# A change to a kernel

A Trainium2 kernel in raw Bass. Each change is traced through the code before it is run; then its result is given, and at the end why.

## The inputs

From the reference program:

~~~python
D_MODEL = 1024
BATCH = 1
SEQ = 1024
DEPTH = 1
CHUNK = 64
MIX_WIDTH = D_MODEL
ATTN_WIDTH = MIX_WIDTH // 2
SSM_WIDTH = MIX_WIDTH - ATTN_WIDTH
HEAD_DIM = 64
N_HEADS = ATTN_WIDTH // HEAD_DIM
Q_BLOCK = 128
SSM_GROUP = 16
N_SSM_GROUPS = SSM_WIDTH // SSM_GROUP
SSM_STATE = 64
DT_MIN = 1e-3
DT_MAX = 1e-1
IN_WIDTH = 3 * ATTN_WIDTH + N_HEADS + SSM_WIDTH
N_EXPERTS = 32
TOP_K = 4
D_FF = D_MODEL
SWIGLU_LIMIT = 7.0
SWIGLU_ALPHA = 1.702
MOE_BLOCK = 128
PLE_DIM = 256
NORM_EPS = 1e-5
kernel_name = "hymba_s5_fox_moe_ple_encoder"
~~~

The reference program's inputs, by name, type and shape:

~~~text
x: float32 [1, 1024, 1024]
p: float32 [1, 1, 1024, 256]
norm_mix_g: float32 [1, 1024]
w_in: float32 [1, 1024, 2056]
b_f: float32 [1, 8]
lam_re: float32 [1, 32, 64]
lam_im: float32 [1, 32, 64]
log_dt: float32 [1, 32]
b_re: float32 [1, 32, 64, 16]
b_im: float32 [1, 32, 64, 16]
c_re: float32 [1, 32, 16, 64]
c_im: float32 [1, 32, 16, 64]
d_skip: float32 [1, 512]
w_glu: float32 [1, 512, 512]
b_glu: float32 [1, 512]
attn_out_g: float32 [1, 512]
ssm_out_g: float32 [1, 512]
w_out: float32 [1, 1024, 1024]
norm_ffn_g: float32 [1, 1024]
w_router: float32 [1, 1024, 32]
b_router: float32 [1, 32]
w_gu: float32 [1, 32, 1024, 2048]
b_gu: float32 [1, 32, 2048]
w_dn: float32 [1, 32, 1024, 1024]
b_dn: float32 [1, 32, 1024]
norm_ple_g: float32 [1, 1024]
w_ple_gate: float32 [1, 1024, 1024]
w_ple_proj: float32 [1, 256, 1024]
norm_final_g: float32 [1024]
~~~

## The kernel

This version passes the check below. Parts that the changes do not touch are left out, as marked.

~~~python
from contextlib import ExitStack
import math
import numpy as np
import concourse.bass as bass
from concourse import mybir
ALU = mybir.AluOpType
ACT = mybir.ActivationFunctionType
F32 = mybir.dt.float32
BF16 = mybir.dt.bfloat16
I32 = mybir.dt.int32
U32 = mybir.dt.uint32
AX_X = mybir.AxisListType.X
AX_XY = mybir.AxisListType.XY
P = 128
D = 1024
T = 1024
KT = D // P
HEADS, DH = 8, 64
QT = T // P
CH = 8
NCH = T // CH
SSW = 512
SC = 16
NG = SSW // SC
GP = NG // 2
NB = 4
GB = GP // NB
E = 32
TOPK = 4
W = 256
FT = 8
WIDTHS = (96, 108, 112, 120, 128, 232, 64, 200, 192, 168, 144, 136)
WMAX = max(WIDTHS)
SPLITS = -(-T // WMAX)
def runs_of(kind):
    last = [c for c in range(len(WIDTHS)) if c + 1 == len(WIDTHS) or kind(WIDTHS[c + 1]) != kind(WIDTHS[c])]
    return [(kind(WIDTHS[c]), c) for c in last]
TURNED = (112, 120, 128, 108) + tuple(w for w in WIDTHS if w > P)
def store_kind(w):
    return ("groups" if w <= 96 else "turned" if w in TURNED else "rows", -(-w // 32))
def turn_kind(w):
    return -(-w // 32) if w in TURNED else 0
GR = 32
ND = 4
DQ = D // ND
NGR = -(-WIDTHS[0] // GR)
NW = len(WIDTHS)
MAXPASS = E + (T * TOPK - E) // WMAX + NW - 1
ROWS = T * TOPK
EPS = 1e-5
FAR = 1e30
O_GMIX, O_GSSM, O_BGLU = 0, 8, 12
O_LR, O_LI, O_LDT = 16, 32, 48
O_BR, O_BI, O_CR, O_CI = 64, 320, 576, 832
O_GATT = 1088
O_GFFN = 1092
N_SMALL = 1100
O_ID, O_TRI, O_IOTA, O_PIDX, O_TID, O_QD, O_MA = 0, 128, 256, 384, 385, 393, 394
N_CONST = 522
PROJ = ([("u", t) for t in range(8)] + [("v", t) for t in range(8)] + [("f", n) for n in range(2)]
        + [("k", m, n) for m in range(4) for n in range(2)] + [("q", m, n) for m in range(4) for n in range(2)])
PIECES = [(k, b) for b in range(NB) for k in ("prep", "state", "out")]
PIECE_AFTER = {}
OUT_BANK = [0] * (NB - 1) + [6]
_n = 0
for _i, _u in enumerate(PROJ):
    if _u[0] in "vkq":
        _n += 1
        if _n % 2 == 0:
            PIECE_AFTER[_i] = PIECES[_n // 2 - 1]
WO_BANK = [0, 2, 4] + [2 * (w % 2) for w in range(3, 16)]
TILES = [(p, i) for p in range(HEADS // 2) for i in (0, 7, 1, 6, 2, 5, 3, 4)]
NT = len(TILES)
AHEAD = 3
UNITS = [sum(1 + (i >= 4) for _, i in TILES[:s]) for s in range(NT + 1)]
def turn_groups(i):
    return [(0, 0), (1, 0)] if i < 4 else [(0, 0), (0, 1), (1, 1), (1, 0)]
def build(nc, x_cm, x_tm, pT, small, consts, b_f, d_skipT, b_router, gains, w_in, w_glu, w_out,
          w_router, w_router_q, w_gu, w_dn, b_exp, b_gu, b_dn, w_ple_gate, w_ple_proj, out, hs, ys, cum):
    with ExitStack() as ctx:
        sem = {}
        def S(name):
            if name not in sem:
                sem[name] = ctx.enter_context(nc.semaphore(name))
            return sem[name]
        base = (nc.sbuf_base + 127) // 128 * 128
        R_Q = base
        R_H = R_Q + 32768
        R_K = R_H + 32768
        R_V = R_K + 32768
        R_PT = R_V + 16640
        R_U = R_PT + 18432
        R_S = R_U + 16384
        R_C = R_S + 48640
        cursor = [R_C]
        def at(name, shape, dt, offset):
            return nc.alloc_sbuf_tensor_at(name, shape, dt, offset=offset)
        def sb(name, shape, dt=F32):
            size = int(np.prod(shape[1:])) * (2 if dt == BF16 else 4)
            t = at(name, shape, dt, cursor[0])
            cursor[0] += (size + 31) // 32 * 32
            return t
        ps = ctx.enter_context(nc.psum_tensor("ps", [P, 8, 512], F32))
        cst = sb("cst", [P, O_MA])
        par = sb("par", [P, N_SMALL])
        ident = cst[:, O_ID:O_ID + P]
        tri = cst[:, O_TRI:O_TRI + P]
        iota32 = cst[:, O_IOTA:O_IOTA + 32]
# ... lines 109 to 155 left out
        kA = at("kA", [P, HEADS // 2, T], F32, R_K)
        vA = at("vA", [P, QT, 512], F32, R_V)
        cumb = at("cumb", [P, 2, 2, T], F32, R_K + 16384)
        sc01 = at("sc01", [P, 2, 2, T], F32, R_Q)
        sc23 = at("sc23", [P, 2, 2, T], F32, R_H + 16384)
        probT = at("probT", [P, 2, 2, QT, P], F32, R_PT)
        attnT = at("attnT", [P, 4, T], F32, R_H)
        u = at("u", [P, NG, CH, SC], F32, R_U)
# ... lines 164 to 223 left out
        CW = (NW * 33 * 4 + 31) // 32 * 32
# ... lines 225 to 232 left out
        cbase = at("cbase", [P, NW, 33], F32, R_S + 24768)
        assert 5 * CW <= 8192 and 24768 + CW <= 26912 and 46080 + CW <= 48192
        slf = at("slf", [P, 32], F32, o); o += 128
        fold = at("fold", [P, 3, 32], F32, R_S + 48192)
# ... lines 237 to 239 left out
        before = at("before", [1, 32], F32, R_V + 33920)
# ... lines 241 to 278 left out
        assert o <= R_C
        def scores_of(s):
            return sc01[:, s % 2] if s % 4 < 2 else sc23[:, s % 2]
        def quarter_rows(t, a_):
            return hs[ND * P * t:ND * P * t + ND * P, :].rearrange("(r j a) d -> a j r d", r=4, a=ND)[a_]
        def turn_32(v, dst, src):
            return v.transpose(dst.rearrange("p c (r j) -> p r c j", r=4), src.rearrange("p (r c i) -> p r c i", r=4, i=32))
        block = ctx.enter_context(nc.Block())
        @block.sync
        def _(sp):
# ... lines 289 to 299 left out
            def toeplitz(b):
                sp.wait_ge(S("kd_ready"), b + 1)
                for t in range(CH):
                    sp.dma_start(toep[SC * t:SC * t + SC, :, SC * t:P], ksb[:, :, 0:P - SC * t]).then_inc(S("tp_ld"), 16)
# ... lines 304 to 308 left out
            def cum_rows(p):
                sp.dma_start(cumb[:, p % 2, :, :], cum[2 * p:2 * p + 2, :].unsqueeze(0).to_broadcast([P, 2, T])).then_inc(S(f"cb_ld{p % 2}"), 16)
# ... lines 311 to 314 left out
            cum_rows(1)
            sp.wait_ge(S("sy_mm"), NB)
            sp.dma_start(wglu[:, :, :], w_glu).then_inc(S("glu_ld"), 16)
            for p in (2, 3):
                sp.wait_ge(S("low_ready"), 2 * UNITS[8 * (p - 1)])
                cum_rows(p)
            sp.wait_ge(S("gel_out"), 8)
            for r in range(4):
                for a_ in range(4):
                    sp.dma_start(gx[32 * a_:32 * a_ + 32, r, :, :], gtm[32 * r:32 * r + 32, a_, :, :]).then_inc(S("gx_ld"), 16)
            sp.wait_ge(S("tr_mm"), 2 * UNITS[NT])
            sp.dma_start(x1[:, :, :], x_tm).then_inc(S("out_ld"), 16)
            sp.dma_start(gffn[:, :], gains[:, 0:D]).then_inc(S("glu_ld"), 16)
# ... lines 328 to 343 left out
            def gu_chunk(e, f):
                sp.dma_start(wg[:, f], w_gu[bass.ds(e, 1), f].rearrange("o p k g m -> (o p) k g m")).then_inc(S(f"in_ld{f}"), 16)
# ... lines 346 to 356 left out
            def wait_at(name, value):
                sp.wait_ge(S(name), value)
                sp.sem_inc(S("passed"), 1)
            def table(b):
                e = sp.value_load(passrow[0:1, bass.ds(4 * b, 1)], min_val=0, max_val=E - 1)
                return e
            def dn_chunk(e, j):
                sp.dma_start(wd[:, 2 * j:2 * j + 2], w_dn[bass.ds(e, 1), j].rearrange("o p f m -> (o p) f m")).then_inc(S(f"dn_ld{j}"), 16)
# ... lines 365 to 392 left out
        def _(pool):
            g = nc.gpsimd
            chain = [0]
            def link(ins):
                chain[0] += 1
                ins.then_inc(S("pool_chain"), 1)
                pool.wait_ge(S("pool_chain"), chain[0])
# ... lines 400 to 417 left out
            def bc(a, n):
                return a.unsqueeze(2).to_broadcast([P, GB, n, SC])
            def bt(a, n):
                return a.unsqueeze(3).to_broadcast([P, GB, n, SC])
            pool.wait_ge(S("coef_ready"), 1)
            for b in range(NB):
# ... lines 424 to 465 left out
                pool.wait_ge(S("xi_ready"), b + 1)
            pool.wait_ge(S("sy_evac"), NB)
            gel_f = gel[:, :, :, :].rearrange("p g t c -> p (g t c)")
            u_f = u[:, :, :, :].rearrange("p g t c -> p (g t c)")
            def gelu_in(q):
                c = slice(512 * q, 512 * q + 512)
                link(g.tensor_tensor(gel_f[:, c], u_f[:, c], u_f[:, c], ALU.mult))
                link(g.tensor_scalar(gel_f[:, c], gel_f[:, c], 0.044715, 1.0, ALU.mult, ALU.add))
                g.tensor_tensor(gel_f[:, c], gel_f[:, c], u_f[:, c], ALU.mult).then_inc(S("gel_in"), 1)
            def gelu_out(q):
                c = slice(512 * q, 512 * q + 512)
                gs = slice(4 * q, 4 * q + 4)
                pool.wait_ge(S("gel_th"), q + 1)
                link(g.tensor_scalar(gel_f[:, c], gel_f[:, c], 1.0, 0.5, ALU.add, ALU.mult))
                g.tensor_tensor(gtm[:, q // 2, :, 64 * (q % 2):64 * (q % 2) + 64].rearrange("p t (g c) -> p g t c", c=SC), gel[:, gs, :, :], u[:, gs, :, :], ALU.mult).then_inc(S("gel_out"), 1)
            def head_squares(p):
                pool.wait_ge(S("at_evac"), 8 * p + 8)
                for n in range(2):
                    c = slice(512 * n, 512 * n + 512)
# ... lines 485 to 496 left out
            for s in range(NT):
                _, i = TILES[s]
                pool.wait_ge(S("rd_ready"), s + 1)
                for a_ in range(2):
                    rows = scores_of(s)[:, a_, 0:(i + 1) * P]
                    g.tensor_scalar(rows, rows, rden[:, s % 4, a_:a_ + 1], 1.0, ALU.mult, ALU.mult).then_inc(S("pn_ready"), 1)
                if s % 2 == 0 and s < 16:
                    gelu_in(s // 2)
                if 17 <= s < 25:
                    gelu_out(s - 17)
                if s >= 11 and s % 8 == 3:
                    head_squares(s // 8 - 1)
            head_squares(3)
            def gather(half, rows, groups=4):
                for r in range(groups):
                    g.indirect_dma_start(xg[:, half, DQ * r:DQ * r + DQ], None, hs[:, :], bass.IndirectOffsetOnAxis(ap=rows[:, r, half:half + 1], axis=0)
                                         ).then_inc(S(f"rows{half}_ld"), 16)
# ... lines 514 to 530 left out
            def wait_at(name, value):
                pool.wait_ge(S(name), value)
                pool.sem_inc(S("passed"), 1)
            def gather_pass(b, ahead):
                n_then = pool.value_load(passrow[0:1, bass.ds(4 * b + 4 * ahead + 2, 1)], min_val=0, max_val=W)
                wait_at("xt_evac", b + ahead)
                g.tensor_copy(rowc[:, :, :], rowq[:, :, bass.ds(2 * b + 2 * ahead, 2)]).then_inc(S("rowc_ready"), 1)
                wait_at("rowc_ready", b + ahead)
                gather(0, rowc)
                with pool.If(n_then > P):
                    gather(1, rowc)
                with pool.Else():
                    for r in range(4):
                        pool.dma_start(xg[32 * r:32 * r + 32, 1, 0:32], b_router[32 * r:32 * r + 32, :]).then_inc(S("rows1_ld"), 16)
# ... lines 545 to 583 left out
        def _(act):
# ... lines 585 to 594 left out
            def piece(kind, b):
                if kind == "prep":
                    act.wait_ge(S("ut_mm"), b + 1)
                    a.activation(ugT[:, :, :], ps[:, 0:2, :].rearrange("p b (s j) -> p (b s) j", j=NCH), ACT.Copy).then_inc(S("ut_evac"), 1)
                    act.wait_ge(S("bt_mm"), b + 1)
                    a.activation(bm_r[:, :, :], ps[:, 6, :].rearrange("p (s j) -> p s j", j=P), ACT.Copy)
                    a.activation(bm_i[:, :, :], ps[:, 7, :].rearrange("p (s j) -> p s j", j=P), ACT.Copy).then_inc(S("bt_evac"), 1)
                    act.wait_ge(S("kk_mm"), b + 1)
                    for gp in range(GB):
                        ins = a.activation(ksb[:, 2 * gp:2 * gp + 2, :], ps[32 * gp:32 * gp + SC, 0:2, 0:P], ACT.Copy)
                    ins.then_inc(S("k_evac"), 1)
                if kind == "out":
                    act.wait_ge(S("sy_mm"), b + 1)
                    for s in range(2):
                        g0 = 2 * b * GB
                        ins = a.activation(u[:, g0 + s:g0 + 2 * GB:2].rearrange("p g t c -> p g (t c)"), ps[:, OUT_BANK[b] + s, :].rearrange("p (g n) -> p g n", g=GB), ACT.Copy)
                    ins.then_inc(S("sy_evac"), 1)
            def s5_angles():
                act.wait_ge(S("par_ld"), 16)
                act.wait_ge(S("small_ld"), 80)
                a.activation(cf[:, 0, :], par[:, O_LDT:O_LDT + GP], ACT.Exp).then_inc(S("angle_step"), 1)
                act.wait_ge(S("angle_step"), 2)
                a.activation(cf[:, 2, :], cf[:, 1, :], ACT.Exp)
                a.activation(cf[:, 3, :], cf[:, 1, :], ACT.Exp, scale=float(CH))
                a.activation(cf[:, 6, :], cf[:, 4, :], ACT.Sin)
                a.activation(cf[:, 7, :], cf[:, 5, :], ACT.Sin).then_inc(S("angle_step"), 1)
            for i, un in enumerate(PROJ):
# ... lines 622 to 629 left out
                        s5_angles()
                elif un[0] == "v":
                    a.activation(vA[:, un[1], :], ps[:, bank, :], ACT.Copy,
                                 scale=rtok[:, 8 + un[1]:9 + un[1]]).then_inc(S("pj_evac"), 1)
                elif un[0] == "f":
                    if un[1] == 1:
                        act.wait_ge(S("lf_in"), 1)
                        a.activation(azf[:, :], azf[:, :], ACT.Exp, scale=-1.0).then_inc(S("act_chain"), 1)
                        act.wait_ge(S("act_chain"), 1)
                        a.activation(azf[:, :], azf[:, :], ACT.Ln, bias=1.0).then_inc(S("lf_out"), 1)
                if i in PIECE_AFTER and i < len(PROJ) - 1:
                    piece(*PIECE_AFTER[i])
            def exp(s):
                _, i = TILES[s]
                for a_ in range(2):
                    act.wait_ge(S("low_ready"), 2 * UNITS[s + 1] - 1 + a_)
                    rows = scores_of(s)[:, a_, 0:(i + 1) * P]
                    a.activation(rows, rows, ACT.Exp, bias=low[:, s % 4, a_:a_ + 1], scale=-1.0,
                                 accum_out=den[:, s % 4, a_:a_ + 1]).then_inc(S("exp_done"), 1)
            def turned_first(s):
                _, i = TILES[s]
                if s >= 2:
                    act.wait_ge(S("pv_mm"), s - 1)
                for j, (a_, c) in enumerate(turn_groups(i)):
                    if j % 2 == 0:
                        n = min(4, i + 1 - 4 * c)
                        act.wait_ge(S("tr_mm"), 2 * UNITS[s] + j + 1)
                        a.activation(probT[:, s % 2, a_, 4 * c:4 * c + n, :], ps[:, 4, 0:n * P].rearrange("p (k q) -> p k q", q=P),
                                     ACT.Copy).then_inc(S("ta_evac"), 1)
            exp(0)
            piece("out", NB - 1)
            for s in range(1, AHEAD):
                exp(s)
            for s in range(NT):
                turned_first(s)
                if s + AHEAD < NT:
                    exp(s + AHEAD)
                if s % 2 == 0 and 2 <= s < 18:
                    q = s // 2 - 1
                    act.wait_ge(S("gel_in"), q + 1)
                    c = gel[:, 4 * q:4 * q + 4, :, :].rearrange("p g t c -> p (g t c)")
                    a.activation(c, c, ACT.Tanh, scale=math.sqrt(2 / math.pi)).then_inc(S("gel_th"), 1)
            for n in range(8):
                co, hf = n // 2, n % 2
                act.wait_ge(S("gl_mm"), n + 1)
                a.activation(sgl[:, n % 2, :], ps[:, 4 + n % 2, :], ACT.Sigmoid, bias=par[:, O_BGLU + co:O_BGLU + co + 1]).then_inc(S("gl_sig"), 1)
                act.wait_ge(S("gl_out"), n + 1)
                a.activation(sqs[:, co, hf * 512:hf * 512 + 512], osg[:, n % 2, :], ACT.Square)
                a.activation(ssmT[:, co, hf * 512:hf * 512 + 512], osg[:, n % 2, :], ACT.Copy,
                             scale=par[:, O_GSSM + co:O_GSSM + co + 1]).then_inc(S("ssm_ready"), 1)
            act.wait_ge(S("sm_ready"), 1)
            a.activation(rss[:, :], rss[:, :], ACT.Sqrt).then_inc(S("sd_ready"), 1)
            def ffn_norm(t):
                act.wait_ge(S("x1_ready"), t + 1)
                a.activation(hn[:, t, :], x1[:, t, :], ACT.Square, accum_out=ssum[:, t:t + 1]).then_inc(S("row_sq"), 1)
                act.wait_ge(S("row_ms"), t + 1)
                a.activation(ssum[:, t:t + 1], ssum[:, t:t + 1], ACT.Sqrt).then_inc(S("row_sd"), 1)
# ... lines 687 to 700 left out
            a.activation(ssum[:, 7:8], ssum[:, 7:8], ACT.Sqrt).then_inc(S("row_sd"), 1)
            a.activation(selq[:, :, :, :], ident.rearrange("p (r j) -> p r j", r=4).unsqueeze(2).to_broadcast([P, 4, ND, 32]), ACT.Copy).then_inc(S("selq_ready"), 1)
            act.wait_ge(S("top_ready"), 1)
            a.activation(ex4[:, :, :], ex4[:, :, :], ACT.Exp).then_inc(S("ge_ready"), 1)
# ... lines 705 to 707 left out
            act.wait_ge(S("hs_st"), 16 * 6)
            def gates_in(half, part):
                t = 4 * half + part
                for k in range(TOPK):
                    ins = a.activation(gsp[:, k, t, :], oh[:, t, k, :], ACT.Copy, scale=gates[:, t, k:k + 1])
                if part == 3:
                    ins.then_inc(S("gs_ready"), 1)
            def gates_turned(half):
                act.wait_ge(S("cnt_mm"), 3 + half)
                a.activation(gdT[:, half, :], ps[:, 7, half * P:half * P + P], ACT.Copy).then_inc(S("ht_evac"), 1)
            def bias_out(r):
                for j in range(4):
                    act.wait_ge(S("wo_mm"), 17 + 4 * r + j)
                    a.activation(x1[:, 4 * (r // 2) + j, 512 * (r % 2):512 * (r % 2) + 512], ps[:, 2 + j, :], ACT.Copy).then_inc(S("wo_evac"), 1)
            def tokens_in(q):
                act.wait_ge(S("hot_ready"), q + 1)
                for t in (2 * q, 2 * q + 1):
                    c = ohc[:, TOPK * t:TOPK * t + TOPK, :].rearrange("p k c -> p (k c)")
                    a.activation(c, c, ACT.Copy, scale=tid[:, t:t + 1]).then_inc(S("tok_ready"), 1)
            for part in range(4):
                gates_in(0, part)
            gates_turned(0)
            gates_in(1, 0)
            act.wait_ge(S("hs_st"), 16 * 8)
            bias_out(0)
            for part in range(1, 4):
                gates_in(1, part)
            gates_turned(1)
            for q in range(4):
# ... lines 737 to 739 left out
            def y_out(b, n):
                act.wait_ge(S("y_free"), b + 1)
                act.wait_ge(S("dn_mm"), b * 4 + 4)
                ins = a.activation(yb[:, 0, 0:512], ps[:, 2, :], ACT.Copy)
                if n > 512:
                    ins = a.activation(yb[:, 0, 512:n], ps[:, 3, 0:n - 512], ACT.Copy)
                ins.then_inc(S("y_evac"), 1)
# ... lines 747 to 758 left out
            def ple_norm(t):
                act.wait_ge(S("x2_ready"), t + 1)
                a.activation(sqj[:, :], x1[:, t, :], ACT.Square, accum_out=ssum[:, t:t + 1]).then_inc(S("row_sq"), 1)
                act.wait_ge(S("row_ms"), t + 9)
                a.activation(ssum[:, t:t + 1], ssum[:, t:t + 1], ACT.Sqrt).then_inc(S("row_sd"), 1)
            def gate_in(t):
                act.wait_ge(S("nt_mm"), t + 1)
                a.activation(xnT[:, t % 2, :, :].rearrange("p k j -> p (k j)"), ps[:, 0:2, :].rearrange("p b n -> p (b n)"),
                             ACT.Copy).then_inc(S("nt_evac"), 1)
            def ple_gate(t, n):
                act.wait_ge(S("pg_mm"), 2 * t + n + 1)
                if t:
                    act.wait_ge(S("x3_half"), 2 * t + n - 1)
                a.activation(sgp[:, n * 512:n * 512 + 512], ps[:, 2 + n, :], ACT.Sigmoid).then_inc(S("pg_sig"), 1)
            def fin_norm(t):
                a.activation(sdj[:, :], ones[:, 0:1], ACT.Sqrt)
                if t < 7:
                    act.wait_ge(S("x3_half"), 2 * t + 2)
                    a.activation(sqj[:, :], x1[:, t, :], ACT.Square, accum_out=rstd[:, t:t + 1]).then_inc(S("zs_ready"), 1)
                else:
                    act.wait_ge(S("x3_half"), 2 * t + 1)
                    a.activation(sqj[:, 0:512], x1[:, t, 0:512], ACT.Square, accum_out=rstd[:, 0:1]).then_inc(S("zs_ready"), 1)
                    act.wait_ge(S("x3_half"), 2 * t + 2)
                    a.activation(sqj[:, 512:D], x1[:, t, 512:D], ACT.Square, accum_out=rstd[:, t:t + 1]).then_inc(S("zs_ready"), 1)
                act.wait_ge(S("zm_ready"), t + 1)
                a.activation(rstd[:, t:t + 1], rstd[:, t:t + 1], ACT.Sqrt).then_inc(S("zd_ready"), 1)
# ... lines 785 to 800 left out
        def _(dve):
            v = nc.vector
            chain = [0]
            def link(ins):
                chain[0] += 1
                ins.then_inc(S("dve_chain"), 1)
                dve.wait_ge(S("dve_chain"), chain[0])
            v.memset(ones[:, :], 1.0).then_inc(S("ones_ready"), 1)
            lr, li = par[:, O_LR:O_LR + GP], par[:, O_LI:O_LI + GP]
            C = lambda i: cf[:, i, :]
# ... lines 811 to 832 left out
            def cmul(o_r, o_i, a_r, a_i, b_r, b_i, x, y):
                v.tensor_tensor(x, a_r, b_r, ALU.mult)
                link(v.tensor_tensor(y, a_i, b_i, ALU.mult))
                link(v.tensor_tensor(o_r, x, y, ALU.subtract))
                v.tensor_tensor(x, a_r, b_i, ALU.mult)
                link(v.tensor_tensor(y, a_i, b_r, ALU.mult))
                link(v.tensor_tensor(o_i, x, y, ALU.add))
# ... lines 840 to 948 left out
            dve.wait_ge(S("small_ld"), 80)
            v.tensor_copy(ident_b[:, :], ident)
            dve.wait_ge(S("par_ld"), 16)
            dve.wait_ge(S("small_ld"), 80)
# ... lines 953 to 958 left out
            for i, un in enumerate(PROJ):
# ... lines 960 to 985 left out
                if i in PIECE_AFTER:
                    kind, b = PIECE_AFTER[i]
                    if kind == "state":
                        batch_scan(b)
                    if kind == "out" and b + 1 < NB:
                        batch_coef(b + 1)
            def row_low(s):
                p, i = TILES[s]
                if s >= 4:
                    dve.wait_ge(S("tr_mm"), 2 * UNITS[s - 3])
                for c in range(1 + (i >= 4)):
                    un = UNITS[s] + c
                    w = min(512, (i + 1) * P - 512 * c)
                    dve.wait_ge(S("s_mm"), un + 1)
                    for a_ in range(2):
                        lo = low[:, s % 4, a_:a_ + 1]
                        if c:
                            dve.wait_ge(S("low_ready"), 2 * un - 1 + a_)
                        v.tensor_tensor_reduce(scores_of(s)[:, a_, 512 * c:512 * c + w], ps[:, 2 * (un % 2) + a_, 0:w],
                                               cumb[:, p % 2, a_, 512 * c:512 * c + w], 1.0, lo if c else 3e38,
                                               ALU.add, ALU.min, lo).then_inc(S("low_ready"), 1)
            def recip(s):
                dve.wait_ge(S("exp_done"), 2 * s + 2)
                v.reciprocal(rden[:, s % 4, :], den[:, s % 4, :]).then_inc(S("rd_ready"), 1)
            def turned_second(s):
                _, i = TILES[s]
                if s >= 2:
                    dve.wait_ge(S("pv_mm"), s - 1)
                for j, (a_, c) in enumerate(turn_groups(i)):
                    if j % 2:
                        n = min(4, i + 1 - 4 * c)
                        dve.wait_ge(S("tr_mm"), 2 * UNITS[s] + j + 1)
                        v.tensor_copy(probT[:, s % 2, a_, 4 * c:4 * c + n, :],
                                      ps[:, 5, 0:n * P].rearrange("p (k q) -> p k q", q=P)).then_inc(S("tb_evac"), 1)
            def heads_out(s):
                p, i = TILES[s]
                dve.wait_ge(S("pv_mm"), s + 1)
                v.tensor_copy(attnT[:, p, :].rearrange("p (t j) -> p j t", j=NCH)[:, 16 * i:16 * i + 16, :],
                              ps[:, 6 + s % 2, 0:P].rearrange("p (j t) -> p j t", t=CH)).then_inc(S("at_evac"), 1)
            dve.wait_ge(S("c_st"), 16)
            dve.wait_ge(S("pj_evac"), len(PROJ))
            dve.wait_ge(S("cb_ld0"), 16)
            for s in range(AHEAD):
                row_low(s)
            recip(0)
            row_low(AHEAD)
            recip(1)
            for s in range(NT):
                if s + 2 < NT:
                    recip(s + 2)
                if s and s + AHEAD < NT:
                    if (s + AHEAD) % 8 == 0:
                        p = (s + AHEAD) // 8
                        dve.wait_ge(S(f"cb_ld{p % 2}"), 16 * (p // 2) + 16)
                    row_low(s + AHEAD)
                turned_second(s)
                if s >= 1:
                    heads_out(s - 1)
                if s >= NT - AHEAD:
                    if s == NT - AHEAD:
                        dve.wait_ge(S("gx_ld"), 256)
                    for r in ((0, 1), (2,), (3,))[s - NT + AHEAD]:
                        v.transpose(gT[:, :, :].rearrange("p c (t r j) -> p r t c j", r=4, j=32)[:, r],
                                    gx[:, r, :, :].rearrange("p t (c i) -> p t c i", i=32)).then_inc(S("gt_evac"), 1)
            heads_out(NT - 1)
            def add_squares(n):
                co, hf = n // 2, n % 2
                dve.wait_ge(S("ssm_ready"), n + 1)
                if n >= 4:
                    dve.wait_ge(S("sqs_ready"), n - 3)
                half = sqs[:, 0, hf * 512:hf * 512 + 512]
                v.tensor_tensor(half, half, sqs[:, co, hf * 512:hf * 512 + 512], ALU.add).then_inc(S("sqs_ready"), 1)
            for n in range(8):
                co, hf = n // 2, n % 2
                dve.wait_ge(S("gl_sig"), n + 1)
                if n >= 2:
                    dve.wait_ge(S("ssm_ready"), n - 1)
                v.tensor_tensor(osg[:, n % 2, :], gT[:, co, hf * 512:hf * 512 + 512], sgl[:, n % 2, :], ALU.mult).then_inc(S("gl_out"), 1)
                if n >= 3:
                    add_squares(n - 1)
# ... lines 1066 to 1070 left out
            def resid_attn(t, n):
                w = 2 * t + n
                xx = x1[:, t, n * 512:n * 512 + 512]
                dve.wait_ge(S("wa_mm"), w + 1)
                link(v.scalar_tensor_tensor(xx, ps[:, WO_BANK[w], :], rss[:, 8 + t:9 + t], xx, ALU.mult, ALU.add))
            def resid_ssm(t, n):
                w = 2 * t + n
                xx = x1[:, t, n * 512:n * 512 + 512]
                dve.wait_ge(S("wo_mm"), w + 1)
                v.scalar_tensor_tensor(xx, ps[:, WO_BANK[w] + 1, :], rss[:, t:t + 1], xx, ALU.mult, ALU.add).then_inc(S("wo_evac"), 1)
            def resid(t, n):
                resid_attn(t, n)
                resid_ssm(t, n)
            def norm_rows(t):
                dve.wait_ge(S("wo_evac"), 2 * t + 2)
                v.nop().then_inc(S("x1_ready"), 1)
                dve.wait_ge(S("row_sq"), t + 1)
                v.tensor_scalar(ssum[:, t:t + 1], ssum[:, t:t + 1], 1.0 / D, EPS, ALU.mult, ALU.add).then_inc(S("row_ms"), 1)
                dve.wait_ge(S("row_sd"), t + 1)
                link(v.reciprocal(rstd[:, t:t + 1], ssum[:, t:t + 1]))
                v.scalar_tensor_tensor(hn[:, t, :], x1[:, t, :], rstd[:, t:t + 1], gffn[:, :], ALU.mult, ALU.mult).then_inc(S("hn_ready"), 1)
            def logit_parts(t):
                dve.wait_ge(S("rt_mm"), t + 1)
                v.tensor_copy(lgp[:, t % 2, :], ps[:, 6 + t % 2, 0:P]).then_inc(S("part_evac"), 1)
# ... lines 1095 to 1118 left out
            def router_turn(t):
                dve.wait_ge(S(f"quart_ld{t % 2}"), 64 * (t // 2) + 64)
                if t >= 2:
                    dve.wait_ge(S("rt_mm"), t - 1)
                turn_32(v, h2T[:, t % 2, :, :], hq[:, t % 2, :]).then_inc(S("ht_evac"), 1)
            link(v.tensor_reduce(fold[:, 0, :], ident.rearrange("p (j e) -> p e j", j=4), AX_X, ALU.add))
            link(v.tensor_copy(fold[:, 1:3, :], fold[:, 0:1, :].to_broadcast([P, 2, 32])))
            link(v.tensor_tensor(wr[:, :, :], wr[:, :, :], par[:, O_GFFN:O_GFFN + KT].unsqueeze(2).to_broadcast([P, KT, 32]), ALU.mult))
# ... lines 1127 to 1159 left out
            R = lambda i: rt[:, i, :]
            RW = R(3)
# ... lines 1162 to 1188 left out
            link(v.tensor_tensor(cbase[:, :, 0:32], cmask[:, :, 0:32], cnum[:, :, 0:32], ALU.mult))
            v.tensor_copy(first[:, :], before[:, 31:32]).then_inc(S("first_ready"), 1)
            link(v.tensor_reduce(R(4), cbase[:, :, 0:32].rearrange("p c e -> p e c"), AX_X, ALU.add))
            link(v.tensor_tensor(cin[:, :, 0:32], cmask[:, :, 0:32], cwid[:, :, 0:32], ALU.mult))
# ... lines 1193 to 1236 left out
            def turn_in(half):
                return v.transpose(xT[:, :, P * half:P * half + P].rearrange("p c (r j) -> p r c j", r=4),
                                   xg[:, half, :].rearrange("p (r c i) -> p r c i", r=4, i=32))
# ... lines 1240 to 1255 left out
                def glu_out(f):
                    dve.wait_ge(S("sig_ready"), b * FT + f + 1)
                    v.tensor_tensor(tb[:, f % 2, :], gb[:, f % 2, :], sg[:, f % 2, :], ALU.mult).then_inc(S("tb_ready"), 1)
                    dve.wait_ge(S("tb_ready"), b * FT + f + 1)
                    v.scalar_tensor_tensor(actT[:, f, :], ub[:, f % 2, :], -6.0, tb[:, f % 2, :],
                                           ALU.max, ALU.mult).then_inc(S("act_ready"), 1)
# ... lines 1262 to 1339 left out
        def _(pe):
            m = nc.tensor
            pe.wait_ge(S("ones_ready"), 1)
            def keep_busy(n):
                for _ in range(n):
                    m.matmul(ps[:, 7, 384:512], ones[:, :], ones[:, :], start=True, stop=True, skip_group_check=True)
            keep_busy(16)
            def piece(kind, b):
                if kind == "prep":
                    if b == 0:
                        pe.wait_ge(S("par_ld"), 16)
                        pe.wait_ge(S("small_ld"), 80)
                        pe.wait_ge(S("pj_evac"), 8)
                        pe.wait_ge(S("rtok_ready"), 1)
                    else:
                        pe.wait_ge(S("sy_evac"), b)
                    for s in range(2 * GB):
                        g = 2 * GB * b + s
                        ins = m.transpose(ps[:, s // 4, (s % 4) * P:(s % 4) * P + P], u[:, g, :, :].rearrange("p t c -> p (t c)"), ident)
                    ins.then_inc(S("ut_mm"), 1)
                    pe.wait_ge(S("coef_r"), b + 1)
                    pe.wait_ge(S("coef_i"), b + 1)
                    for s in range(GB):
                        m.transpose(ps[:, 6, s * P:s * P + P], ba_r[:, s, :, :].rearrange("p t c -> p (t c)"), ident)
                        ins = m.transpose(ps[:, 7, s * P:s * P + P], ba_i[:, s, :, :].rearrange("p t c -> p (t c)"), ident)
                    ins.then_inc(S("bt_mm"), 1)
                    pe.wait_ge(S("ut_evac"), b + 1)
                    for part, (o_b, ca) in enumerate(((O_BR, ca_r), (O_BI, ca_i))):
                        for gp in range(GB):
                            col = GB * b + gp
                            for hf in (0, 64):
                                ins = m.matmul(ps[32 * gp:32 * gp + SC, hf // 64, 0:P], par[hf:hf + 64, o_b + col * SC:o_b + col * SC + SC],
                                               ca[hf:hf + 64, gp, 0:CH, :], start=(part == 0), stop=(part == 1), skip_group_check=True)
                    ins.then_inc(S("kk_mm"), 1)
                elif kind == "state":
                    pe.wait_ge(S("bt_evac"), b + 1)
                    for bank, bm in ((6, bm_r), (7, bm_i)):
                        for s in range(2 * GB):
                            gp, hf = s // 2, 64 * (s % 2)
                            ins = m.matmul(ps[hf:hf + 64, bank, gp * P:gp * P + P], bm[:, gp, hf:hf + 64], ugT[:, s, :], start=True, stop=True)
                    ins.then_inc(S("z_mm"), 1)
                else:
                    pe.wait_ge(S("k_evac"), b + 1)
                    pe.wait_ge(S("tp_ld"), 16 * CH * (b + 1))
                    for s in range(2 * GB):
                        m.matmul(ps[:, OUT_BANK[b] + s % 2, (s // 2) * P:(s // 2) * P + P], ugT[:, s, :], toep[:, s, :],
                                 start=(s < 2), stop=False, skip_group_check=True)
                    pe.wait_ge(S("xr_ready"), b + 1)
                    pe.wait_ge(S("xi_ready"), b + 1)
                    for xs, ca in ((xs_r, ca_r), (xs_i, ca_i)):
                        for s in range(2 * GB):
                            gp, hf = s // 2, 64 * (s % 2)
                            ins = m.matmul(ps[:, OUT_BANK[b] + s % 2, gp * P:gp * P + P], xs[hf:hf + 64, gp, :], ca[hf:hf + 64, gp, 1:CH + 1, :],
                                           start=False, stop=(xs is xs_i), skip_group_check=True)
                    ins.then_inc(S("sy_mm"), 1)
            def u_step(t, k):
                return m.matmul(ps[:, 2 + t, :], hT[:, k, t:T:CH], w_u[:, k, :], start=(k == 0), stop=(k == KT - 1))
            for k in range(KT // 2 + 1):
                pe.wait_ge(S("h_ready"), k + 1)
# ... lines 1399 to 1405 left out
            for t in range(4):
# ... lines 1407 to 1409 left out
                if t == 1:
                    pe.wait_ge(S("ms_ready"), 1)
                    pe.wait_ge(S("small_ld"), 80)
                    for c in range(16):
                        toks = rbc[:, c:T:CH] if c < 8 else rbc[:, (c - 8) * P:(c - 7) * P]
                        ins = m.transpose(ps[:, (0, 1, 6, 7)[c // 4], (c % 4) * P:(c % 4) * P + P], toks, ident)
                    ins.then_inc(S("rtok_mm"), 1)
            for i, un in enumerate(PROJ):
# ... lines 1418 to 1439 left out
                        ins = m.matmul(ps[:, bank, :], w_[:, k, un[1] * P:un[1] * P + P], hT[:, k, 512 * un[2]:512 * un[2] + 512],
                                       start=(k == 0), stop=(k == KT - 1))
                ins.then_inc(S("pj_mm"), 1)
                if i in PIECE_AFTER and i < len(PROJ) - 1:
                    piece(*PIECE_AFTER[i])
            def scores(s):
                p, i = TILES[s]
                for c in range(1 + (i >= 4)):
                    un = UNITS[s] + c
                    if un >= 2:
                        pe.wait_ge(S("low_ready"), 2 * un - 2)
                    w = min(512, (i + 1) * P - 512 * c)
                    diag = (i * P) // 512 == c
                    for a_ in range(2):
                        hf = DH * a_
                        ins = m.matmul(ps[:, 2 * (un % 2) + a_, 0:w], qA[hf:hf + DH, p, i * P:i * P + P],
                                       kA[hf:hf + DH, p, 512 * c:512 * c + w], start=True, stop=not diag)
                    if diag:
                        for a_ in range(2):
                            ins = m.matmul(ps[:, 2 * (un % 2) + a_, w - P:w], ident_b[:, :], mask_qk[:, :], start=False, stop=True)
                    ins.then_inc(S("s_mm"), 1)
            def turn_probs(s, part):
                _, i = TILES[s]
                for j, (a_, c) in enumerate(turn_groups(i)):
                    if j // 2 != part:
                        continue
                    n = min(4, i + 1 - 4 * c)
                    before = UNITS[s] + part
                    pe.wait_ge(S("pn_ready"), 2 * s + 1 + a_)
                    if before:
                        pe.wait_ge(S("tb_evac" if j % 2 else "ta_evac"), before)
                    for k in range(n):
                        ins = m.transpose(ps[:, 4 + j % 2, k * P:k * P + P], scores_of(s)[:, a_, (4 * c + k) * P:(4 * c + k) * P + P], ident)
                    ins.then_inc(S("tr_mm"), 1)
            def values(s):
                p, i = TILES[s]
                pe.wait_ge(S("ta_evac"), UNITS[s + 1])
                pe.wait_ge(S("tb_evac"), UNITS[s + 1])
                if s >= 2:
                    pe.wait_ge(S("at_evac"), s - 1)
                else:
                    pe.wait_ge(S("sy_evac"), NB)
                for k in range(i + 1):
                    for a_ in range(2):
                        hf = DH * a_
                        ins = m.matmul(ps[hf:hf + DH, 6 + s % 2, 0:P], vA[:, k, P * p + hf:P * p + hf + DH], probT[:, s % 2, a_, k, :],
                                       start=(k == 0), stop=(k == i))
                ins.then_inc(S("pv_mm"), 1)
            pe.wait_ge(S("pj_evac"), len(PROJ) - 2)
            pe.wait_ge(S("sy_evac"), NB - 1)
            pe.wait_ge(S("k_evac"), NB)
            scores(0)
            pe.wait_ge(S("pj_evac"), len(PROJ))
            scores(1)
            piece("out", NB - 1)
            for s in range(2, AHEAD):
                scores(s)
            for s in range(NT):
                if s + AHEAD < NT:
                    scores(s + AHEAD)
                turn_probs(s, 0)
                if s >= 1:
                    values(s - 1)
                turn_probs(s, 1)
            values(NT - 1)
            pe.wait_ge(S("gt_evac"), 4)
            pe.wait_ge(S("glu_ld"), 16)
            pe.wait_ge(S("ta_evac"), UNITS[NT])
            pe.wait_ge(S("tb_evac"), UNITS[NT])
            for n in range(8):
                co, hf = n // 2, n % 2
                if n >= 2:
                    pe.wait_ge(S("gl_sig"), n - 1)
                for k in range(4):
                    ins = m.matmul(ps[:, 4 + n % 2, :], wglu[:, k, co * P:co * P + P], gT[:, k, hf * 512:hf * 512 + 512],
                                   start=(k == 0), stop=(k == 3))
                ins.then_inc(S("gl_mm"), 1)
            def row_squares():
                pe.wait_ge(S("sqs_ready"), 6)
                pe.wait_ge(S("sqa_ready"), 3)
                for c in range(16):
                    sq = sqs[:, 0, c * P:c * P + P] if c < 8 else sqat[:, (c - 8) * P:(c - 7) * P]
                    ins = m.matmul(ps[:, 7, c:c + P], sq, ones[:, :], start=True, stop=True, skip_group_check=True)
                ins.then_inc(S("ss_mm"), 1)
            def attn_part(t, n, ks=range(4)):
                w = 2 * t + n
                if w >= 3:
                    pe.wait_ge(S("wo_evac"), w - 1)
                for k in ks:
                    ins = m.matmul(ps[:, WO_BANK[w], :], attnT[:, k, t * P:t * P + P], wout[:, k, n * 512:n * 512 + 512], start=(k == 0), stop=(k == 3))
                if ks[-1] == 3:
                    ins.then_inc(S("wa_mm"), 1)
            def ssm_part(t, n, ks=range(4)):
                w = 2 * t + n
                for k in ks:
                    ins = m.matmul(ps[:, WO_BANK[w] + 1, :], ssmT[:, k, t * P:t * P + P], wout[:, 4 + k, n * 512:n * 512 + 512],
                                   start=(k == 0), stop=(k == 3))
                if ks[-1] == 3:
                    ins.then_inc(S("wo_mm"), 1)
            def project(t, n):
                attn_part(t, n)
                ssm_part(t, n)
            def turn_block(t, h):
                pe.wait_ge(S("wo_evac"), 2 * t + h + 1)
                if t == 7 and h == 0:
                    pe.wait_ge(S("ht_evac"), 7)
                for k in range(4 * h, 4 * h + 4):
                    ins = m.transpose(ps[:, 4 + h, (k % 4) * P:(k % 4) * P + P], x1[:, t, k * P:k * P + P], ident)
                ins.then_inc(S("ht_mm"), 1)
            def route(t):
                pe.wait_ge(S("ht_evac"), t + 1 if t < 7 else 9)
                if t >= 2:
                    pe.wait_ge(S("rt_evac"), t - 1)
                for k in range(KT):
                    j = 32 * (k % 4)
                    ins = m.matmul(ps[j:j + 32, 6 + t % 2, 0:P], (wr if t >= 6 else wrq)[:, k, :], h2T[:, t % 2, k, :],
                                   start=(k < 4), stop=(k >= 4), skip_group_check=True)
                ins.then_inc(S("rt_mm"), 1)
            def fold_parts(t):
                pe.wait_ge(S("part_evac"), t + 1)
                m.matmul(ps[:, 6 + t % 2, 256:352], lgp[:, t % 2, :], fold[:, :, :].rearrange("p j e -> p (j e)"),
                         start=True, stop=True, skip_group_check=True).then_inc(S("lg_mm"), 1)
# ... lines 1562 to 1600 left out
            def gates_turn(half):
                pe.wait_ge(S("gs_ready"), half + 1)
                for k in range(TOPK):
                    ins = m.matmul(ps[:, 7, half * P:half * P + P], gsp[:, k, 4 * half:4 * half + 4, :].rearrange("p t e -> p (t e)"), ident,
                                   start=(k == 0), stop=(k == TOPK - 1), skip_group_check=True)
                ins.then_inc(S("cnt_mm"), 1)
            ends = []
            def load_end():
                c = len(ends)
                ends.append(pe.value_load(endi[0:1, c:c + 1], min_val=c + 1, max_val=MAXPASS))
            def rows_in(r, loads=0):
                for j in range(4):
                    m.matmul(ps[:, 2 + j, :], ident, x1[:, 4 * (r // 2) + j, 512 * (r % 2):512 * (r % 2) + 512], start=True, stop=False,
                             skip_group_check=True)
                    if j < loads:
                        load_end()
            def bias(r, banks, alone):
                i, n = r // 2, r % 2
                for j in range(4):
                    ins = m.matmul(ps[:, banks[j], :], gdT[32 * j:32 * j + 32, i, :], bdn[32 * j:32 * j + 32, 512 * n:512 * n + 512],
                                   start=alone, stop=True, skip_group_check=True)
                    if not alone:
                        ins.then_inc(S("wo_mm"), 1)
                if alone:
                    ins.then_inc(S("wo_mm"), 1)
# ... lines 1626 to 1658 left out
            def down_cols(f, quarter, n):
                return wd[:, f, :].rearrange("p (o r i) -> p r o i", r=4, i=32)[:, quarter:quarter + n]
            def expert_pass(b, w):
                pe.wait_ge(S("xt_evac"), b + 1)
# ... lines 1663 to 1724 left out
            def turn_tail(t):
                pe.wait_ge(S("xn_ready"), t + 1)
                if t:
                    pe.wait_ge(S("nt_evac"), t)
                for k in range(KT):
                    ins = m.transpose(ps[:, k // 4, (k % 4) * P:(k % 4) * P + P], xn[:, t % 2, k * P:k * P + P], ident)
                ins.then_inc(S("nt_mm"), 1)
            def gate(t, n):
                if n == 0:
                    pe.wait_ge(S("nt_evac"), t + 1)
                if t:
                    pe.wait_ge(S("pg_sig"), 2 * t + n - 1)
                for k in range(KT):
                    ins = m.matmul(ps[:, 2 + n, :], xnT[:, t % 2, k, :], wpg[:, k, n * 512:n * 512 + 512], start=(k == 0), stop=(k == KT - 1))
                ins.then_inc(S("pg_mm"), 1)
# ... lines 1740 to 1746 left out
def shape_constants():
    c = np.zeros((P, N_CONST), np.float32)
    i = np.arange(P)
    c[:, O_ID:O_ID + P] = np.eye(P, dtype=np.float32)
    c[:, O_TRI:O_TRI + P] = (i[:, None] < i[None, :])
    c[:, O_MA:O_MA + P] = np.where(i[None, :] <= i[:, None], 0.0, FAR)
    c[:, O_IOTA:O_IOTA + P] = np.arange(P)
    c[:, O_TID:O_TID + 8] = i[:, None] + P * np.arange(8)
    c[:, O_PIDX] = i
    c[:, O_QD] = i // 32
    return c
def kernel(x, p, norm_mix_g, w_in, b_f, lam_re, lam_im, log_dt, b_re, b_im, c_re, c_im, d_skip, w_glu, b_glu,
# ... lines 1759 to 1762 left out
    A = np.asarray
    cont = np.ascontiguousarray
    def col(a):
        return A(a).reshape(-1, P).T
    def kmaj(a):
        a = A(a)
        return cont(a.reshape(-1, P, a.shape[-1]).transpose(1, 0, 2))
    def quarters(a):
        a = A(a)
        return cont(a.reshape(ND, KT, 32, a.shape[-1]).transpose(0, 2, 1, 3).reshape(P, KT, a.shape[-1]))
    def quarters_512(a):
        a = A(a)
        return cont(a.reshape((4, 4, 32) + a.shape[1:]).swapaxes(1, 2).reshape((P, 4) + a.shape[1:]))
    def pairs(a):
        a = A(a)
        a = a.reshape((GP, 2, 64) + a.shape[2:])
        return np.moveaxis(a, 0, 2).reshape(P, -1)
# ... lines 1780 to 1789 left out
    ins = {
        "x_cm": kmaj(x2.T), "x_tm": x2.reshape(P, 8, D), "pT": ple, "small": small, "consts": shape_constants(),
        "b_f": A(b_f).reshape(8, 1), "d_skipT": A(d_skip).reshape(NG, SC).T,
        "b_router": np.broadcast_to(A(b_router).reshape(1, E), (P, E)),
        "gains": np.broadcast_to(np.concatenate([A(norm_ffn_g[0]), A(norm_ple_g[0]), A(norm_final_g)]), (P, 3 * D)),
        "w_in": kmaj(w_in[0]), "w_glu": quarters_512(A(w_glu[0]).reshape(SSW, 4, 4, 32).transpose(0, 2, 1, 3).reshape(SSW, SSW)),
# ... lines 1796 to 1801 left out
    for name, a in ins.items():
        arrays[f"in_{name}"] = cont(a)
        aps.append(nc.dram_tensor(f"in_{name}", a.shape, mybir.dt.from_np(a.dtype), kind="ExternalInput").ap())
    out = nc.dram_tensor("out", (P, 8, D), F32, kind="ExternalOutput").ap()
    hs = nc.dram_tensor("normalised_rows", (ND * T, DQ), F32).ap()
    ys = nc.dram_tensor("expert_rows", (ROWS + W, D), F32).ap()
    cum = nc.dram_tensor("gate_sums", (HEADS, T), F32).ap()
# ... lines 1809 to 1812 left out
~~~

## The check

Each version is built for the chip and then run in the instruction-level simulator with its race detector on. The run must end, and the outputs must be finite and agree with the reference within bounds. A version can fail by a data race, a semaphore race, a deadlock, NaN or inf, wrong values, a read of memory that it has not written, or a refusal by the build. The simulator fills memory that was never written with NaN and refuses most reads of bytes that still belong to an earlier tile. The race detector takes semaphore waits and drains, with what follows from them, as order. Queue order serves between TensorE's matmuls and transposes, except in the row-tile case below; on another engine it does not order a compute instruction's write after an earlier compute instruction's read, whatever the distance. It also counts as data races, when nothing orders them, two engines on one PSUM bank and 32-partition quadrant, reads included; two matmuls from different row tiles of one tiling mode into one bank and quadrant; and two Pool instructions in which different Q7 cores both read or both write the same 16 partitions, the cores being counted from each operand's start partition. A wait on an engine's compute instruction covers its earlier compute instructions. Most reads of SBUF or PSUM bytes last written under another tensor's name are refused, padding included.

## Change 1, to the kernel above

~~~diff
--- before.py
+++ after.py
@@ -75,6 +75,8 @@
 UNITS = [sum(1 + (i >= 4) for _, i in TILES[:s]) for s in range(NT + 1)]
 def turn_groups(i):
     return [(0, 0), (1, 0)] if i < 4 else [(0, 0), (0, 1), (1, 1), (1, 0)]
+def turn_bank(un, j):
+    return 4 + (2 * un + j % 2) % 3
 def build(nc, x_cm, x_tm, pT, small, consts, b_f, d_skipT, b_router, gains, w_in, w_glu, w_out,
           w_router, w_router_q, w_gu, w_dn, b_exp, b_gu, b_dn, w_ple_gate, w_ple_proj, out, hs, ys, cum):
     with ExitStack() as ctx:
@@ -654,7 +656,7 @@
                     if j % 2 == 0:
                         n = min(4, i + 1 - 4 * c)
                         act.wait_ge(S("tr_mm"), 2 * UNITS[s] + j + 1)
-                        a.activation(probT[:, s % 2, a_, 4 * c:4 * c + n, :], ps[:, 4, 0:n * P].rearrange("p (k q) -> p k q", q=P),
+                        a.activation(probT[:, s % 2, a_, 4 * c:4 * c + n, :], ps[:, turn_bank(UNITS[s] + j // 2, j), 0:n * P].rearrange("p (k q) -> p k q", q=P),
                                      ACT.Copy).then_inc(S("ta_evac"), 1)
             exp(0)
             piece("out", NB - 1)
@@ -1016,12 +1018,12 @@
                         n = min(4, i + 1 - 4 * c)
                         dve.wait_ge(S("tr_mm"), 2 * UNITS[s] + j + 1)
                         v.tensor_copy(probT[:, s % 2, a_, 4 * c:4 * c + n, :],
-                                      ps[:, 5, 0:n * P].rearrange("p (k q) -> p k q", q=P)).then_inc(S("tb_evac"), 1)
+                                      ps[:, turn_bank(UNITS[s] + j // 2, j), 0:n * P].rearrange("p (k q) -> p k q", q=P)).then_inc(S("tb_evac"), 1)
             def heads_out(s):
                 p, i = TILES[s]
                 dve.wait_ge(S("pv_mm"), s + 1)
                 v.tensor_copy(attnT[:, p, :].rearrange("p (t j) -> p j t", j=NCH)[:, 16 * i:16 * i + 16, :],
-                              ps[:, 6 + s % 2, 0:P].rearrange("p (j t) -> p j t", t=CH)).then_inc(S("at_evac"), 1)
+                              ps[:, 7, 0:P].rearrange("p (j t) -> p j t", t=CH)).then_inc(S("at_evac"), 1)
             dve.wait_ge(S("c_st"), 16)
             dve.wait_ge(S("pj_evac"), len(PROJ))
             dve.wait_ge(S("cb_ld0"), 16)
@@ -1464,25 +1466,29 @@
                     if j // 2 != part:
                         continue
                     n = min(4, i + 1 - 4 * c)
-                    before = UNITS[s] + part
+                    un = UNITS[s] + part
                     pe.wait_ge(S("pn_ready"), 2 * s + 1 + a_)
-                    if before:
-                        pe.wait_ge(S("tb_evac" if j % 2 else "ta_evac"), before)
+                    if turn_bank(un, j) == 6:
+                        pe.wait_ge(S("sy_evac"), NB)
+                    if j % 2 and un >= 1:
+                        pe.wait_ge(S("ta_evac"), un)
+                    if j % 2 == 0 and un >= 2:
+                        pe.wait_ge(S("tb_evac"), un - 1)
                     for k in range(n):
-                        ins = m.transpose(ps[:, 4 + j % 2, k * P:k * P + P], scores_of(s)[:, a_, (4 * c + k) * P:(4 * c + k) * P + P], ident)
+                        ins = m.transpose(ps[:, turn_bank(un, j), k * P:k * P + P], scores_of(s)[:, a_, (4 * c + k) * P:(4 * c + k) * P + P], ident)
                     ins.then_inc(S("tr_mm"), 1)
             def values(s):
                 p, i = TILES[s]
                 pe.wait_ge(S("ta_evac"), UNITS[s + 1])
                 pe.wait_ge(S("tb_evac"), UNITS[s + 1])
-                if s >= 2:
-                    pe.wait_ge(S("at_evac"), s - 1)
+                if s >= 1:
+                    pe.wait_ge(S("at_evac"), s)
                 else:
                     pe.wait_ge(S("sy_evac"), NB)
                 for k in range(i + 1):
                     for a_ in range(2):
                         hf = DH * a_
-                        ins = m.matmul(ps[hf:hf + DH, 6 + s % 2, 0:P], vA[:, k, P * p + hf:P * p + hf + DH], probT[:, s % 2, a_, k, :],
+                        ins = m.matmul(ps[hf:hf + DH, 7, 0:P], vA[:, k, P * p + hf:P * p + hf + DH], probT[:, s % 2, a_, k, :],
                                        start=(k == 0), stop=(k == i))
                 ins.then_inc(S("pv_mm"), 1)
             pe.wait_ge(S("pj_evac"), len(PROJ) - 2)
@@ -1498,9 +1504,9 @@
                 if s + AHEAD < NT:
                     scores(s + AHEAD)
                 turn_probs(s, 0)
+                turn_probs(s, 1)
                 if s >= 1:
                     values(s - 1)
-                turn_probs(s, 1)
             values(NT - 1)
             pe.wait_ge(S("gt_evac"), 4)
             pe.wait_ge(S("glu_ld"), 16)
~~~

### Trace

1. The hunks, in order.
- `turn_bank(un, j) = 4 + (2*un + j%2) % 3`: the probability transposes rotate over PSUM banks 4, 5, 6.
- ScalarE `turned_first` reads `turn_bank(UNITS[s] + j//2, j)` in place of bank 4.
- VectorE `turned_second` reads the same expression in place of bank 5; `heads_out` reads bank 7 in place of `6 + s%2`.
- TensorE `turn_probs`: new bank; `sy_evac >= NB` before bank 6; odd j waits `ta_evac >= un`, even j waits `tb_evac >= un-1`. The old same-parity wait at `before` is removed.
- `values(s)` writes bank 7 only and waits `at_evac >= s` from s = 1.
- TensorE loop: `turn_probs(s, 1)` moves ahead of `values(s-1)`.

2. Numbers. Each pair runs i = 0,7,1,6,2,5,3,4 with 1,2,1,2,... units, so UNITS = 0,1,3,4,6,...; UNITS[31] = 46, UNITS[32] = 48. Group g = 2*un + j%2 = 2*UNITS[s] + j, running 0..95, bank 4 + g%3. Do writer and readers agree? TensorE has `j // 2 == part`, so un = UNITS[s] + j//2, the readers' expression. Group g raises `tr_mm` to g+1, and both readers wait `2*UNITS[s] + j + 1` = g+1. The groups are still issued in order, so bank and count match.

3. Is a bank overwritten before its last reader finishes? The earlier user of g's bank is g-3, of the other parity.
- g = 3 (un 1, odd, bank 4): g = 0 was read by ScalarE as unit 0; wait `ta_evac >= 1`.
- g = 4 (un 2, even, bank 5): g = 1 was read by VectorE as unit 0; wait `tb_evac >= 1`.
- g = 5 (un 2, bank 6): g = 2 is ScalarE unit 1; wait `ta_evac >= 2`.
- g = 50 (un 25, bank 6): g = 47 is VectorE unit 23; wait `tb_evac >= 24`.
- g = 95 (un 47, bank 6): g = 92 is ScalarE unit 46; wait `ta_evac >= 47`.
In general, odd g has g-3 = 2(un-1), which needs count un; even g has g-3 = 2(un-2)+1, which needs count un-1. Each semaphore has one incrementing engine, once per unit. The waits are exact.

4. Can ScalarE and VectorE meet on one bank? The Trainium skill, "PSUM — Partial Sum Buffer", states that two engines on one bank and quadrant collide even when both only read. The read of g waits `tr_mm >= g+1`, and that transpose waited on the read of g-3. The chain read(g-3), write(g), read(g) is all semaphore waits, which separates the two readers.

5. First uses. Banks 4 and 5 at g = 0 and 1 carry only the `pn_ready` wait, and come after `pe.wait_ge(S("pj_evac"), len(PROJ))`; the projection's bank choice is left out, but that wait covers every projection evacuation. Bank 6 is first turned into at g = 2 (s = 1). `OUT_BANK[3] = 6`, so `piece("out", 3)` writes banks 6 and 7 and ScalarE reads both, incrementing `sy_evac` to 4 on the second read. `if turn_bank(un, j) == 6: pe.wait_ge(S("sy_evac"), NB)` covers it. Earlier readers of bank 6: ScalarE's `bm_r` copies precede that instruction on the same engine. The readers of the state results are in `batch_scan`, which is left out; those calls are issued on VectorE ahead of `row_low(0)`, and TensorE reaches g = 2 behind `low_ready` waits in `scores`, which cover earlier VectorE instructions. Nothing printed is left unordered at g = 2.

6. Bank 7 as a single output buffer. `values(s)` writes `ps[hf:hf+64, 7, 0:P]`; `heads_out(s)` waits `pv_mm >= s+1` and raises `at_evac` to s+1. `values(1)` waits `at_evac >= 1`, `values(31)` waits `at_evac >= 31`: each time the read of tile s-1. `values(0)` waits `sy_evac >= NB`. Does `start=(k == 0)` of one head clear the other's bits? The heads write partitions 0-63 and 64-127, different quadrants, and the PSUM page says groups in different quadrants of a bank are independent. Both matmuls take 128-partition operands, so they are one row tile. The printed `keep_busy(16)` on bank 7 runs at the start of TensorE's stream. The accumulation is sound.

7. Does the new order deadlock? TensorE step s: scores(s+3), turns of s, `values(s-1)`. VectorE step s: recip(s+2), row_low(s+3), `turned_second(s)`, `heads_out(s-1)`. Both copy routines wait `pv_mm >= s-1`, i.e. `values(s-2)`, issued in TensorE step s-1.
- s = 1 (i = 7, g = 2..5): g = 3 needs `ta_evac >= 1` (ScalarE step 0); g = 4 needs `tb_evac >= 1` (VectorE step 0); g = 5 needs `ta_evac >= 2`, ScalarE's copy of g = 2 in `turned_first(1)`, which needs only `tr_mm >= 3`. Before it ScalarE runs exp(3), needing row_low(3) from VectorE's prologue. `values(0)` needs both counts at 1.
- s = 2: `values(1)` needs `tb_evac >= 3` and `at_evac >= 1`, both from VectorE step 1; `heads_out(0)` needs `values(0)`, already issued.
- s = 17 (i = 7, UNITS 25): g = 52 needs `tb_evac >= 25`, VectorE step 16, which needs `values(14)` from TensorE step 15. g = 53 needs `ta_evac >= 26`, ScalarE step 17, which needs `values(15)` from TensorE step 16, and earlier exp(19), fed by row_low(19) of VectorE step 16. `values(16)` needs `at_evac >= 16`: `heads_out(15)`, VectorE step 16.
- `pn_ready` for tile s needs recip(s), VectorE step s-2. Pool's `head_squares(0)` at s = 11 waits `at_evac >= 8`, from VectorE step 8.
- Tail: VectorE step 31 does `heads_out(30)` after `values(30)`, then TensorE issues `values(31)`; the final `heads_out(31)` follows. The `gx_ld` wait at VectorE step 29 rests on `gel_out` 8 from Pool step 24.
Every wait points to an earlier step or an earlier group of the same step; no cycle forms.

8. `probT` and score slots. The copies into slot s%2 wait `pv_mm >= s-1`, the read by `values(s-2)`; `values(s)` waits both counts at `UNITS[s+1]`. `row_low(s)` waits `tr_mm >= 2*UNITS[s-3]`, all turns of tile s-4, and the counts kept their meaning in step 2. These hold under the new order.

9. After the loop. The GLU matmuls into banks 4 and 5 wait `ta_evac` and `tb_evac` at 48, which also covers the last reads of bank 6 (g = 92, 95). `WO_BANK` uses 0, 2, 4 and their neighbours. Bank 7 is next written by `row_squares`, behind `sqs_ready >= 6`; those adds follow `heads_out(31)` on VectorE, so the wait covers that read. `route` on banks 6 and 7 comes after `ht_evac`; its call sites are left out. Bank 7 already held tile 31, and bank 6's last read now lies before the GLU waits.

10. Legality. Transposes write at most 4 × 128 = 512 fp32 columns, one bank; the operands keep engine, dtype and name `ps`; each read covers `0:n*P`, exactly what its group wrote. No space is added.

11. Weighing. No printed access lacks an order, and no wait cycle appeared. The riskiest new access is the transpose into bank 6 at g = 2, closed by the `sy_evac >= NB` wait; next come the cross-parity reuse waits of step 3, exact with no slack, and `at_evac >= s` on bank 7. The version is forecast to pass.

Verdict before the run: it passes the check (chance of passing: 90 in 100).

### Result

The version passed the check.

## Why change 1 passed

A near version failed with a data race:

~~~text
PsumBankConflict: PSUM bank conflict (core 0): PE WRITE(ps) and the earlier DVE READ(ps) both use PSUM bank 7, partitions 0-31, and nothing orders them: the earlier instruction is DVE instruction #291 and engine PE is only synchronized with DVE instructions through #290.
Prior Instruction I-4346 : DVE TensorCopy wait:S[pv_mm]>=1 out=[dt.float32@attnT_99_set:[[4096, 128], [1, 16], [128, 8]]] in=[dt.float32@ps_set+3584:[[4096, 128], [1, 128]]]  update:S[at_evac]++1
[cut]
~~~

From that version to this one:

~~~diff
--- before.py
+++ after.py
@@ -1024,5 +1024,5 @@
                 dve.wait_ge(S("pv_mm"), s + 1)
                 v.tensor_copy(attnT[:, p, :].rearrange("p (t j) -> p j t", j=NCH)[:, 16 * i:16 * i + 16, :],
-                              ps[:, 7, P * (s % 2):P * (s % 2) + P].rearrange("p (j t) -> p j t", t=CH)).then_inc(S("at_evac"), 1)
+                              ps[:, 7, 0:P].rearrange("p (j t) -> p j t", t=CH)).then_inc(S("at_evac"), 1)
             dve.wait_ge(S("c_st"), 16)
             dve.wait_ge(S("pj_evac"), len(PROJ))
@@ -1482,6 +1482,6 @@
                 pe.wait_ge(S("ta_evac"), UNITS[s + 1])
                 pe.wait_ge(S("tb_evac"), UNITS[s + 1])
-                if s >= 2:
-                    pe.wait_ge(S("at_evac"), s - 1)
+                if s >= 1:
+                    pe.wait_ge(S("at_evac"), s)
                 else:
                     pe.wait_ge(S("sy_evac"), NB)
@@ -1489,5 +1489,5 @@
                     for a_ in range(2):
                         hf = DH * a_
-                        ins = m.matmul(ps[hf:hf + DH, 7, P * (s % 2):P * (s % 2) + P], vA[:, k, P * p + hf:P * p + hf + DH], probT[:, s % 2, a_, k, :],
+                        ins = m.matmul(ps[hf:hf + DH, 7, 0:P], vA[:, k, P * p + hf:P * p + hf + DH], probT[:, s % 2, a_, k, :],
                                        start=(k == 0), stop=(k == i))
                 ins.then_inc(S("pv_mm"), 1)
~~~

The most fragile place is bank 7, which now holds the output of every `values(s)` and is read by every `heads_out(s)`. The rule is in the Trainium skill, "PSUM — Partial Sum Buffer": two engines on one bank and 32-partition quadrant collide even at disjoint columns, so the guard goes by bank and quadrant, not by address. The check states the same rule.

The line that keeps it right is `if s >= 1: pe.wait_ge(S("at_evac"), s)`. `heads_out(s-1)` raises `at_evac` to s, so TensorE writes bank 7 only after the previous tile's read has completed.

The near version split bank 7 into columns `P * (s % 2)` and kept `if s >= 2: pe.wait_ge(S("at_evac"), s - 1)`. That wait covers the last reader of the same columns, not of the bank. The message names the reader: the VectorE copy with `wait:S[pv_mm]>=1`, which is `heads_out(0)`, at `ps_set+3584` = 7 × 512. The writer's line is cut; the printed loop leaves only `values(1)`, since `values(0)` precedes that read and `values(2)` waits `at_evac >= 1`; `values(1)` there waited on `sy_evac`, `ta_evac` and `tb_evac >= 3`. That last count comes from `turned_second(1)`, the copy just before `heads_out(0)`, which fits "synchronized through #290" against #291. In the original kernel the same lag-two wait was safe because `6 + s % 2` put neighbouring tiles in different banks.

On a chip. No chip run of this version is shown, and a pass in the simulator leaves that open.

The trace in hindsight. Step 6 decided the case: it paired `at_evac >= s` with the read of tile s-1, the order that the near version lacked. Step 3's reuse waits recount correctly (g = 50 needs `tb_evac >= 24`, g = 95 needs `ta_evac >= 47`). The last step ranked the bank 6 transpose above bank 7; the near run failed on bank 7. Step 5 rested on left-out lines (`batch_scan`, the projection banks), and step 9 on the left-out call sites of `row_squares` and `route`. The pass settles both for the race detector, and shows no deadlock under the new order of step 7.

To carry over. When a change moves alternating matmul outputs from two PSUM banks into one, check that the writer waits for the bank's most recent reader on another engine. Disjoint columns of one bank and quadrant do not stand in for that wait.
